# A change to a kernel

A Trainium2 kernel in Tile. Each change is traced through the code before it is run; then its result is given, and at the end why.

## The inputs

From the reference program:

~~~python
D_MODEL = 1024
BATCH = 1
SEQ = 512
DEPTH = 2
HEAD_DIM = 64
ROPE_THETA = 500000.0
ROPE_FRAC = 4
QBLK = 128
EPS = 1e-6
DIFF_HEADS = 4
DIFF_DC = HEAD_DIM // 2
DIFF_DV = HEAD_DIM
MLSTM_HEADS = 4
MLSTM_DQK = HEAD_DIM
MLSTM_DV = HEAD_DIM
MLSTM_CHUNK = 64
CONV_W = 4
SB_HEADS = 4
SB_D = HEAD_DIM
DSA_HEADS = 4
DSA_D = HEAD_DIM
IDX_HEADS = 8
IDX_D = 32
DSA_TOPK_MAX = 256
N_BRANCH = 4
BRANCH_W = 4 * HEAD_DIM
D_FF = 2816
N_IN = sum(w for _, w in IN_COLS)
kernel_name = "hybrid_gated_diff_mlstm_stickbreak_dsa"
_drawn_inputs = setup_inputs
def setup_inputs(seed: int = 0) -> dict:
    key = jax.random.key(seed)
    ks = jax.random.split(key, 24)
    nrm = lambda k, shape, s: jax.random.normal(k, shape, jnp.float32) * s
    gain = lambda k, shape: 1.0 + 0.01 * jax.random.normal(k, shape, jnp.float32)
    ml_w = 2 * MLSTM_HEADS * MLSTM_DQK
    i_bias = nrm(ks[10], (DEPTH, MLSTM_HEADS), 0.1)
    f_bias = jnp.linspace(3.0, 6.0, MLSTM_HEADS)[None, :] + nrm(ks[11], (DEPTH, MLSTM_HEADS), 0.1)
    positions = (jnp.arange(SEQ, dtype=jnp.int32)[None, :]
                 + jax.random.randint(ks[1], (BATCH, 1), 0, 1024, dtype=jnp.int32))
    return {
        "x": nrm(ks[0], (BATCH, SEQ, D_MODEL), 1.0),
        "positions": positions,
        "ffn1_norm": gain(ks[2], (DEPTH, D_MODEL)),
        "ffn1_w_gu": nrm(ks[3], (DEPTH, D_MODEL, 2 * D_FF), D_MODEL ** -0.5),
        "ffn1_w_down": nrm(ks[4], (DEPTH, D_FF, D_MODEL), D_FF ** -0.5),
        "mix_norm": gain(ks[5], (DEPTH, D_MODEL)),
        "w_in": nrm(ks[6], (DEPTH, D_MODEL, N_IN), D_MODEL ** -0.5),
        "diff_qk_norm": gain(ks[7], (DEPTH, 2, DIFF_DC)),
        "diff_lambda": nrm(ks[8], (DEPTH, 4, DIFF_DC), 0.1),
        "diff_head_norm": gain(ks[9], (DEPTH, DIFF_DV)),
        "ml_conv_w": nrm(ks[12], (DEPTH, CONV_W, ml_w), CONV_W ** -0.5),
        "ml_conv_b": nrm(ks[13], (DEPTH, ml_w), 0.01),
        "ml_gate_bias": jnp.stack([i_bias, f_bias], axis=1),
        "ml_head_norm": gain(ks[14], (DEPTH, MLSTM_DV)),
        "dsa_qk_norm": gain(ks[15], (DEPTH, 2, DSA_D)),
        "w_branch": nrm(ks[16], (DEPTH, N_BRANCH, BRANCH_W, D_MODEL), BRANCH_W ** -0.5),
        "w_out": nrm(ks[17], (DEPTH, D_MODEL, D_MODEL), D_MODEL ** -0.5),
        "ffn2_norm": gain(ks[18], (DEPTH, D_MODEL)),
        "ffn2_w_gu": nrm(ks[19], (DEPTH, D_MODEL, 2 * D_FF), D_MODEL ** -0.5),
        "ffn2_w_down": nrm(ks[20], (DEPTH, D_FF, D_MODEL), D_FF ** -0.5),
    }
def setup_inputs(seed=0):
    import zlib
    import numpy as np
    out = dict(_drawn_inputs(seed))
    spreads = {}
    factors = {'ffn1_norm': 6.032,
     'mix_norm': 3.633,
     'diff_qk_norm': 8.0,
     'diff_head_norm': 36.435,
     'ml_conv_b': 47.793,
     'ml_head_norm': 40.606,
     'dsa_qk_norm': 8.0,
     'ffn2_norm': 8.0}
    for name, (base, spread) in spreads.items():
        noise = np.random.default_rng([zlib.crc32(name.encode()), seed]).standard_normal(out[name].shape)
        drawn = base * np.exp(spread * noise) if base else spread * noise
        out[name] = __import__('jax').numpy.asarray(drawn.astype(out[name].dtype))
    for name, factor in factors.items():
        out[name] = (out[name] * factor).astype(out[name].dtype)
    return out
~~~

## The kernel

This version passes the check below. Parts that the changes do not touch are left out, as marked.

~~~python
import math
from collections import deque
from contextlib import ExitStack, nullcontext
from types import SimpleNamespace
import concourse.bass as bass
import concourse.tile as tile
from concourse import mybir
from concourse._compat import with_exitstack
F32 = mybir.dt.float32
FR = mybir.dt.float32r
BF = mybir.dt.bfloat16
I32 = mybir.dt.int32
AF = mybir.ActivationFunctionType
OP = mybir.AluOpType
AX = mybir.AxisListType
PSUM = bass.MemoryType.PSUM
P = 128
T = 512
NT = T // P
D = 1024
KD = D // P
DEPTH = 2
FF = 2816
FJ = FF // P
FPARTS = ((0, 8), (8, 16), (16, 22))
# ... lines 26 to 38 left out
NCONST = _off
NKEEP = CB["ones"][0]
COLS = ("inv32", "inv64", "sgn32", "sgn64", "rot32", "rot64", "nrot32", "nrot64", "eps", "half", "zero", "mone")
SB = {}
_off = 0
for _n, _w in (("n1", 8), ("nm", 8), ("n2", 8), ("dgq", 1), ("dgk", 1), ("dhg", 1), ("mhg", 1), ("sgq", 1),
               ("sgk", 1), ("cw", 16), ("cb", 4), ("gb", 8), ("lam", 128)):
    SB[_n] = (_off, _w)
    _off += _w
NSMALL = _off
A_TILES = ("sq0", "sk0", "sq1", "sk1", "ki", "iq0", "iq1", "fq0", "fk0", "fq1", "fk1", "dq0", "dq1", "kv",
           "mq0", "mq1", "mk0", "mk1", "mo0", "mo1")
AI = {n: i for i, n in enumerate(A_TILES)}
V_GROUPS = ("f", "s", "m")
IDX_US, SB_US, DIFF_US, ML_US, DSA_US = 1.89, 2.64, 3.5, 3.96, 4.46
FIRST_US, LAST_US, WEIGH_US, NORM_US, SPREAD_US, STACK_US = 7.92, 5.41, 3.0, 2.88, 9.2, 9.84
# ... lines 55 to 61 stand in the diff
def trunk_kernel(ctx, tc, xT, pos, consts, small, wgu1, wdn1, wgu2, wdn2, wia, wig, wiv, wbr, wout, out,
                 depth=DEPTH, stages=("ffn1", "mix", "ffn2"), dbg=None):
    nc = tc.nc
    cpool = ctx.enter_context(tc.tile_pool(name="const", bufs=1))
    spool = ctx.enter_context(tc.tile_pool(name="split", bufs=1))
    wpool = ctx.enter_context(tc.tile_pool(name="weights", bufs=1))
    gpool = ctx.enter_context(tc.tile_pool(name="gemm", bufs=GB, space=PSUM))
    V, S, PE, G = nc.vector, nc.scalar, nc.tensor, nc.gpsimd
    def f32(ap):
        return ap.bitcast(F32)
    def split(src, hi, lo, scale=None):
        if scale is None:
            S.activation(hi, src, AF.Copy)
            V.tensor_sub(lo, src, f32(hi))
        else:
            S.activation(hi, src, AF.Copy, scale=scale)
            V.scalar_tensor_tensor(lo, src, scale, f32(hi), op0=OP.mult, op1=OP.subtract)
    clock, issued = [0.0], deque()
    def mm(out, a, b, start, stop):
        ins = PE.matmul(out, a, b, start=start, stop=stop, skip_group_check=True)
        issued.append((clock[0], ins.ins))
        clock[0] += max(math.prod(b.shape[1:]) * (4 if b.dtype == F32 else 1), 256) / 2400
    def flip(out, a, p=0):
        n = p + a.shape[0]
        PE.transpose(out, a, C("ident")[p:n, p:n])
        clock[0] += 0.11
    def mm3(ps, ah, al, bh, bl, start, stop):
# ... lines 89 to 110 stand in the diff
    xh = [spool.tile([P, T], FR, name=f"xh{i}") for i in range(KD)]
    xl = [spool.tile([P, T], FR, name=f"xl{i}") for i in range(KD)]
    sms = []
    for l in range(depth):
        t = cpool.tile([P, NSMALL], F32, name=f"small{l}")
        sms.append(t)
    def C(name):
        o, w = CB[name]
# ... lines 119 to 122 left out
    def sm(l, name, i=None):
        o, w = SB[name]
        return sms[l][:, o:o + w] if i is None else sms[l][:, o + i:o + i + 1]
    def resident():
        pool = ExitStack()
        xp = pool.enter_context(tc.tile_pool(name="resid", bufs=1, side="right", reuse_waits="tile"))
        x[:] = [xp.tile([P, T], F32, name=f"x{i}") for i in range(KD)]
        return pool
    sums = {}
    def open_sums():
        sums["pool"] = ExitStack()
# ... lines 134 to 141 stand in the diff
    def rsqrt_columns(ps, n, v, y, t, eps=EPS):
        if isinstance(eps, float):
            V.tensor_scalar(v, ps[:, :n], eps, None, op0=OP.add)
        else:
            V.tensor_add(v, ps[:, :n], eps)
        V.tensor_scalar(y.bitcast(I32), v.bitcast(I32), -0.5, float(0x5F3759DF), op0=OP.mult, op1=OP.add)
        for c in (3.0, 12.0, 768.0):
            V.tensor_mul(t, v, y)
            V.tensor_mul(t, t, y)
            V.scalar_tensor_tensor(y, t, -c, y, op0=OP.add, op1=OP.mult)
    def rms_rows(psum):
        v, y, t = [cpool.tile([P, NT], F32, name="rms" + i) for i in "vyt"]
        ps = psum()
        for i in range(NT):
            mm(ps[:, i:i + 1], sums["sum"][:, i * P:(i + 1) * P], C("mean")[:, 0:1], i == 0, True)
        rsqrt_columns(ps, NT, v, y, t)
        r = cpool.tile([P, T], F32, name="rrow")
        spread(r.rearrange("p (t f) -> p t f", t=NT), y[:, :, None], P)
        yield
        ps = psum()
        for i in range(NT):
            flip(ps[:, i * P:(i + 1) * P], r[:, i * P:(i + 1) * P])
        S.activation(r, ps, AF.Copy, scale=-1 / 8192)
        yield r
# ... lines 166 to 179 stand in the diff
                hid = {}
                def hidden(j, pg, pu):
                    t = fp.tile([P, T], F32, name="t", bufs=2)
                    u = fp.tile([P, T], F32, name="u", bufs=2)
                    V.tensor_mul(t, pg, r)
                    S.activation(t, t, AF.Silu)
                    V.tensor_mul(u, pu, r)
                    V.tensor_mul(u, u, t)
                    hh = fp.tile([P, T], FR, name=f"hh{j - j0}")
                    hl = fp.tile([P, T], FR, name=f"hl{j - j0}")
                    split(u, hh, hl)
                    hid[j] = (hh, hl)
                if pi == 1 and wgu is wgu1 and l == 0:
                    setup()
                for j in range(j0, j1):
                    wg, wu = gu_tile(j, 0), gu_tile(j, 1)
                    pg = gpool.tile([P, T], F32, name="g")
                    pu = pp.tile([P, T], F32, name="u", bufs=2)
                    if j == 0:
                        for k in range(KD):
                            gu_mm(pg, wg, k, k == 0, k == KD - 1)
# ... lines 201 to 223 stand in the diff
                            nc.sync.dma_start(out[i * P:(i + 1) * P, :], x[i])
                        else:
                            epilogue(i, next_gain(i))
                            if spill:
                                nc.sync.dma_start(xd[i * P:(i + 1) * P, :], x[i])
    def rotary(rp):
        pi = rp.tile([P, T], I32, name="pi")
        nc.sync.dma_start(pi, pos.to_broadcast([P, T]))
        pf = rp.tile([P, T], F32, name="pf")
        V.tensor_copy(pf, pi)
        for d in (32, 64):
            ang = rp.tile([P, T], F32, name="ang", bufs=2)
            V.tensor_scalar(ang, pf, col(f"inv{d}"), None, op0=OP.mult)
            k = rp.tile([P, T], F32, name="k", bufs=2)
            V.tensor_scalar(k, ang, 1.0 / (2.0 * math.pi), ROUND, op0=OP.mult, op1=OP.add)
            V.tensor_scalar(k, k, -ROUND, None, op0=OP.add)
            for part in TWO_PI:
                V.scalar_tensor_tensor(ang, k, -part, ang, op0=OP.mult, op1=OP.add)
            V.tensor_scalar(ang, ang, -math.pi, math.pi, op0=OP.max, op1=OP.min)
            V.tensor_scalar(k, ang, math.pi / 2, -2 * math.pi, op0=OP.is_gt, op1=OP.mult)
            V.scalar_tensor_tensor(k, ang, math.pi / 2, k, op0=OP.add, op1=OP.add)
            V.tensor_scalar(k, k, -math.pi, math.pi, op0=OP.max, op1=OP.min)
            c = cpool.tile([P, T], F32, name=f"cos{d}")
            s = cpool.tile([P, T], F32, name=f"sin{d}")
            S.activation(s, ang, AF.Sin)
            S.activation(c, k, AF.Sin)
            V.tensor_scalar(s, s, col(f"sgn{d}"), None, op0=OP.mult)
            V.tensor_scalar(c, c, col(f"rot{d}"), col(f"nrot{d}"), op0=OP.mult, op1=OP.add)
            cos[d], sin[d] = c, s
# ... lines 253 to 266 stand in the diff
                        if c:
                            normalize(k, y[4 + k % 4], gain(k), r)
                        elif k == 2:
                            rms = rms_rows(psT)
                            next(rms)
                        elif k == KD - 2:
                            r = next(rms)
                    for i in range(c, c + 2):
                        V.scalar_tensor_tensor(y[i], pss[i - c], 0.125 if A_TILES[i][:2] == "sq" else 1.0, r,
                                               op0=OP.mult, op1=OP.mult)
# ... lines 277 to 310 stand in the diff
            return ap[b * w:(b + 1) * w]
        def blk(i, n=P):
            return slice(i * P, i * P + n)
        tasks, units, done, unit, before = [], [], {}, [None], [None]
        issued.clear()
        live = {"z": 0, "a": 0, "o": 0, "ot": 0, "norm": 0}
        def spawn(gen, key=None):
            tasks.append(SimpleNamespace(due=clock[0], cond=None, gen=gen, key=key))
        def resume(task):
# ... lines 320 to 322 left out
            try:
                with tc.issue_after(before[0]) if before[0] else nullcontext():
                    w = next(task.gen)
            except StopIteration as e:
                tasks.remove(task)
                if task.key:
                    done[task.key] = e.value
# ... lines 330 to 334 left out
        def fill():
            if unit[0] is None:
                u = next((u for u in units if all(n in done for n in u.needs) and (not u.z or live["z"] < 3)), None)
                if u is None:
# ... lines 339 to 342 left out
            if next(unit[0], "end") == "end":
                unit[0] = None
            return True
        def run():
            while tasks or units or unit[0]:
                able = [t for t in tasks if t.cond is None or t.cond()]
                due = [t for t in able if t.due <= clock[0]]
                if due:
                    resume(min(due, key=lambda t: t.due))
                elif not fill():
                    resume(min(able, key=lambda t: t.due))
        def get(key):
            yield lambda: key in done
            return done[key]
        def need(name):
# ... lines 358 to 362 left out
            return (yield from get(name))
        def take(what, n):
            yield lambda: live[what] <= n - 1
            live[what] += 1
        def push(name, gen, needs=(), z=0):
            units.append(SimpleNamespace(name=name, gen=gen, needs=needs, z=z))
        def proj_steps(w, ps):
            for k in range(KD):
                mm3(ps, *w(k * P), xh[k], xl[k], k == 0, k == KD - 1)
# ... lines 372 to 378 stand in the diff
            func = func or (lambda z, ps: S.activation(z, ps, AF.Copy, scale=scale))
            with tc.high_priority(offset=EVPRI):
                rest = func(z, ps)
            if callable(rest):
                rest()
            if after:
                spawn(after(z), name)
            else:
                done[name] = z
        def push_proj(name, needs=(), dst=None, **kw):
            push(name, proj_unit(name, dst=dst, **kw), needs, int(dst is None))
        def v_unit(name):
            g = V_GROUPS.index(name)
            vt = mp.tile([P, NT, 4, 128], FR, name="vf" if name == "f" else "vh")
            vh, vl = vt[:, :, :, :64], vt[:, :, :, 64:]
            if name == "m":
                V.tensor_scalar(vl.rearrange("p t h c -> p (t h) c"),
                                f32(onesr[:, :64])[:, None, :].to_broadcast([P, 16, 64]), 1.0, None, op0=OP.mult)
# ... lines 397 to 403 stand in the diff
                    for t in range(NT):
                        o = pss[t // 2][:, 256 * (t % 2):256 * (t % 2) + 256]
                        mm(o, xh[k][:, blk(t)], hi, k == 0 and t % 2 == 0, False)
                        mm(o, xh[k][:, blk(t)], lo, False, False)
                        mm(o, xl[k][:, blk(t)], hi, False, k == KD - 1)
                    if k < KD - 1:
                        yield
            with tc.high_priority(offset=EVPRI):
                for i in range(2):
# ... lines 413 to 431 stand in the diff
                    mm3(ps, *bw((2 * (n % 2) + k) * P), *done["o_" + name][k], k == 0, k == 1)
# ... lines 433 to 440 stand in the diff
        def push_branch(name, pairs, *needs):
            for i in pairs:
                push(f"{name}{i}", branch_unit(name, i), ("o_" + name, *needs))
        def head_norm(z, w, g, n=P, eps=EPS, squares=None, wait=NORM_US):
            yield from take("norm", 2)
            t, nh = squares or tmp()[:n], n // w
            if squares is None:
                S.activation(t, z, AF.Square)
            yield wait
            ps = psT()
            for i in range(NT):
                mm(ps[:, i * nh:(i + 1) * nh], t[:, blk(i)], C(f"bo{w}")[:n, :n:w], i == 0, True)
            v, u, r = [mp.tile([P, NT * nh], F32, name="hn" + i, bufs=2) for i in "vur"]
# ... lines 454 to 457 left out
            ps = psT()
            for i in range(NT):
                flip(ps[:n, blk(i)], e[:, i * n:(i + 1) * n])
            V.scalar_tensor_tensor(z, z, g[:n], ps[:n], op0=OP.mult, op1=OP.mult)
            live["norm"] -= 1
        def rope(z, d, n=P):
            t, half = tmp()[:n], d // 8
            V.stream_shuffle(t, z, [i + half if i < half else i - half if i < 2 * half else i for i in range(32)])
            G.tensor_mul(z, z, cos[d][:n])
# ... lines 467 to 474 left out
        def hilo(z):
            h, lo = stk(), stk()
            split(z, h, lo)
            return h, lo
        def stack(h, lo, b, order):
            st = stk()
            for i, part in enumerate(order):
                nc.sync.dma_start(f32(st[32 * i:32 * i + 32, :]), f32((h, lo)[part][32 * b:32 * b + 32, :]))
            return st
        def both(z):
            st = [stk(), stk()]
            for i in range(2):
                S.activation(rows(st[i], i), rows(z, i), AF.Copy)
                V.tensor_sub(rows(st[i], 1 - i), rows(z, i), f32(rows(st[i], i)))
            return st
        def twice(z):
            out = []
            for st in hilo(z):
                o = stk()
# ... lines 494 to 496 left out
                out.append((st, o))
            return list(zip(*out))
        def halves(*names):
            parts = []
            for n, how in names:
                parts.append(how((yield from need(n))))
# ... lines 503 to 505 left out
            return parts
        def tanh_half(z, src):
            S.activation(z, src, AF.Tanh, scale=0.5)
            return z
        def silu_conv(ti):
            def func(c, ps):
                z = tmp()
                S.activation(z, ps, AF.Copy)
                S.activation(c, ps, AF.Identity, scale=sm(l, "cw", 4 * ti + 3), bias=sm(l, "cb", ti))
                def rest():
                    for s in range(1, 4):
                        V.scalar_tensor_tensor(c[:, s:], z[:, :T - s], sm(l, "cw", 4 * ti + 3 - s), c[:, s:],
                                               op0=OP.mult, op1=OP.add)
                    tanh_half(z, c)
                    V.scalar_tensor_tensor(c, z, 1.0, c, op0=OP.add, op1=OP.mult)
                return rest
            return func
        def exps(ps, n):
            mx = mp.tile([P, 2], F32, name="mx", bufs=4)
            V.reduce_max(mx[:, 0:1], ps[:, :n], axis=AX.X, negate=True)
            p = tmp("p", 3)
            S.activation(p[:, :n], ps[:, :n], AF.Exp, bias=mx[:, 0:1], accum_out=mx[:, 1:2])
# ... lines 528 to 530 left out
        def new_a():
            yield from take("a", 2)
            return mp.tile([P, 1280], F32, name="a", bufs=2)
        weighing = []
        def weigh(*args):
            me = object()
            weighing.append(me)
            spawn(weigh_steps(me, *args))
        def weigh_steps(me, a, v, h, finish):
            parts = {}
            def turn(j):
                n = T - j * P
                pt = psT()
                for t in range(j, NT):
                    flip(pt[:, blk(t - j)], a[:, aoff(t) + j * P:aoff(t) + j * P + P])
                ah, al = tmp("rh", 2, FR), tmp("rl", 2, FR)
                split(pt[:, :n], ah[:, :n], al[:, :n])
                parts[j] = ah[:, :n], al[:, :n]
            def add(j):
                mm(acc[:, j * P:], v[:, j, h], parts[j][0], j == 0, False)
                mm(acc[:64, j * P:], v[:, j, h, :64], parts[j][1], False, True)
            yield LAST_US
            yield lambda: weighing[0] is me
# ... lines 554 to 567 left out
            weighing.pop(0)
        def gather(ot, hh, acc):
            t = tmp()[:64]
            S.activation(t, acc[64:], AF.Copy)
            V.tensor_add(rows(ot, hh), acc[:64], t)
        def output(name, pr, ot, scale=None):
            yield from take("o", 2)
            oo = tmp("oh", 2, FR), tmp("ol", 2, FR)
            split(ot, *oo, scale)
# ... lines 577 to 579 left out
            outs.append(oo)
# ... lines 581 to 586 left out
        own = {"sq0", "sk0", "sq1", "sk1", "mq0"}
# ... lines 588 to 590 left out
        for n, s in (("dgq", 32 ** -0.5), ("dgk", 1.0), ("sgq", 0.125), ("sgk", 1.0), ("dhg", 1.0 - lam_init),
                     ("mhg", 0.5)):
            gains[n] = mp.tile([P, 1], F32, name=n)
            V.tensor_scalar(gains[n], sm(l, n), -s / 8192, None, op0=OP.mult)
        def sparse_kv(z):
            yield KV_US
            ps = psT()
            for t in range(NT):
                flip(ps[:, t * 64:t * 64 + 64], z[64:, blk(t)], 64)
            v = mp.tile([P, NT, 128], FR, name="dv")
            split(ps[:, :256].rearrange("p (t c) -> p t c", t=NT), v[:, :, :64], v[:, :, 64:])
            yield from head_norm(z[:64], 64, gains["sgk"], 64)
            k = rope(z[:64], 64, 64)
            kh, kl = stk(), stk()
            for i in (0, 64):
                S.activation(kh[i:i + 64], k, AF.Copy)
# ... lines 607 to 614 left out
        push_proj("ki", dst=y[4], after=lambda z: turned(z, 32))
        push_proj("iq0", dst=y[5], after=turned)
        push_proj("iq1", dst=y[6], after=turned)
        push_proj("mq0", dst=y[7], func=silu_conv(0))
        push("vf", v_unit("f"))
        for n, i in (("mk0", 2), ("mq1", 1), ("mk1", 3)):
            push_proj(n, func=silu_conv(i))
        push_branch("sb", (0,))
        push("vm", v_unit("m"), ("o_sb",))
        push_branch("sb", (1,))
# ... lines 625 to 644 left out
        def index_parts():
# ... lines 646 to 650 left out
            parts = []
# ... lines 652 to 661 left out
        def index():
            kst, parts, sts = yield from get("index_parts")
# ... lines 664 to 699 left out
        def gating():
# ... lines 701 to 744 left out
            for j in range(NT):
# ... lines 746 to 758 left out
                split(nm[:, :T - j * P], mst[i:i + 4, c], mst[i + 32:i + 36, c])
                yield GATE_US
            V.tensor_add(mrow, mrow, arow[1])
            S.activation(mrow, mrow, AF.Exp, scale=-1.0)
            V.tensor_scalar(est, f32(selr[:, 0]), 0.0, None, op0=OP.mult)
            split(mrow, est[0:4], est[32:36])
        def stick_breaking():
            spawn(halves(("sq0", both), ("sk0", twice)), "sb0")
            sv, _ = yield from need("vs")
            for pr in range(2):
                qs, ks = yield from get(f"sb{pr}")
                for hh in range(2):
# ... lines 771 to 773 left out
                    for t in range(NT):
                        n = P * (t + 1)
                        ps = psS()
# ... lines 777 to 783 left out
                        S.activation(b[:, :n - 1], th[:, 1:n], AF.Identity, bias=col("half"), scale=-0.5)
                        back = b[:, :n - 1][:, ::-1]
                        V.tensor_tensor_scan(back, back, back, 1.0, op0=OP.mult, op1=OP.bypass)
                        V.scalar_tensor_tensor(a[:, aoff(t):aoff(t) + n], th[:, :n], 1.0, b[:, :n], op0=OP.add,
                                               op1=OP.mult)
# ... lines 789 to 791 left out
                    weigh(a, sv, 2 * pr + hh, two_heads("sb", pr, hh, ot, 0.5))
        def two_heads(name, pr, hh, ot, scale=None):
            def finish(acc):
                gather(ot, hh, acc)
                if hh:
                    spawn(output(name, pr, ot, scale))
            return finish
        def stacks(h):
# ... lines 800 to 808 left out
        def differential():
            lamt = mp.tile([P, 4], F32, name="lamt")
            for i in range(2):
                t_ = mp.tile([P, 32], F32, name="lp", bufs=2)
                lp = sm(l, "lam")
                V.tensor_mul(t_, lp[:, 64 * i:64 * i + 32], lp[:, 64 * i + 32:64 * i + 64])
                V.reduce_sum(lamt[:, i:i + 1], t_, axis=AX.X)
            S.activation(lamt[:, :2], lamt[:, :2], AF.Exp)
            V.tensor_sub(lamt[:, 2:3], lamt[:, 1:2], lamt[:, 0:1])
            V.tensor_scalar(lamt[:, 2:3], lamt[:, 2:3], -lam_init, None, op0=OP.add)
            fv, _ = yield from need("vf")
            for h in range(4):
                pr, hh = divmod(h, 2)
                qs, ks = yield from get(f"stk{h}")
                if h < 3:
                    spawn(stacks(h + 1), f"stk{h + 1}")
                a = yield from new_a()
                if hh == 0:
                    epss = mp.tile([P, NT, 2], F32, name="epss", bufs=2)
                for t in range(NT):
                    n = P * (t + 1)
                    es = []
                    for c in range(2):
                        ps = psS()
                        mm(ps[:, :n], qs[c][:, blk(t)], ks[c][:, :n], True, True)
                        mm(ps[:, blk(t)], identb, mqk, False, True)
                        es.append(exps(ps, n))
                    (p0, s0), (p1, s1) = es
                    e = epss[:, t, hh:hh + 1]
                    V.tensor_scalar(e, s0, s0, EPS, op0=OP.mult, op1=OP.mult)
                    V.reciprocal(s1, s1)
                    V.tensor_scalar(s1, s1, s0, lamt[:, 2:3], op0=OP.mult, op1=OP.mult)
                    V.scalar_tensor_tensor(a[:, aoff(t):aoff(t) + n], p1[:, :n], s1, p0[:, :n], op0=OP.mult, op1=OP.add)
# ... lines 842 to 854 left out
        def mlstm():
            yield from get("gated")
            mv, mvl = yield from need("vm")
            yield lambda: not weighing
            for h in range(4):
                pr, hh = divmod(h, 2)
                if hh == 0:
                    qs, ks = yield from get(f"ml{pr}")
                    ot = yield from new_ot()
                    den = tmp("p", 3)
                else:
                    spawn(*((stacks(0), "stk0") if pr else (halves(("mq1", twice), ("mk1", both)), "ml1")))
                acc = psA()
                last = None
                for j in range(NT):
                    n = T - j * P
                    pm = psS()
# ... lines 872 to 875 left out
                    S.activation(dw[:, :n], pm[:, :n], AF.Exp, bias=ab[:, 0, j, h:h + 1])
                    ps = psS()
                    for part in range(2):
                        mm(ps[:, :n], ks[hh][:, blk(j)], qs[hh][part][:, j * P:], part == 0, part == 1)
                    V.scalar_tensor_tensor(dw[:, :n], ps[:, :n], 0.03125, dw[:, :n], op0=OP.mult, op1=OP.mult)
                    if last:
                        ml_add(acc, mv, mvl, h, *last)
                    last = j, tmp("rh", 2, FR), tmp("rl", 2, FR)
                    split(dw[:, :n], last[1][:, :n], last[2][:, :n])
                    yield ML_US
                ml_add(acc, mv, mvl, h, *last)
                S.activation(rows(ot, hh), acc[:64], AF.Copy)
                S.activation(rows(den, hh), acc[64:], AF.Abs)
                if hh:
                    spawn(ml_rest(pr, ot, den), f"mlo{pr}")
            yield from get("mlo1")
# ... lines 892 to 896 left out
        def ml_rest(pr, ot, den):
            yield DEN_US
            ps = psT()
# ... lines 900 to 902 left out
            S.activation(t, ot, AF.Square)
            S.activation(den, den, AF.Square, scale=EPS ** 0.5)
            V.tensor_add(t, t, den)
            done[f"den{pr}"] = True
            yield from head_norm(ot, 64, gains["mhg"], eps=0.0, squares=t, wait=REST_US)
            zo = yield from need(f"mo{pr}")
            V.scalar_tensor_tensor(ot, zo, 1.0, ot, op0=OP.add, op1=OP.mult)
            live["z"] -= 1
            yield from output("ml", pr, ot)
        def sparse():
            kh, kl, dv = yield from need("kv")
            spawn(halves(("dq0", both)), "dsa0")
            yield from get("selected")
            for h in range(4):
                pr, hh = divmod(h, 2)
                if hh == 0:
                    (qs,) = yield from get(f"dsa{pr}")
                elif pr == 0:
                    spawn(halves(("dq1", both)), "dsa1")
                a = yield from new_a()
                for t in range(NT):
                    n = P * (t + 1)
                    ps = psS()
# ... lines 926 to 930 left out
                    S.activation(a[:, aoff(t):aoff(t) + n], p[:, :n], AF.Copy, scale=rs)
# ... lines 932 to 934 left out
                weigh(a, dv, 0, two_heads("dsa", pr, hh, ot))
        def heads():
            yield from stick_breaking()
            yield from index()
            done["index"] = True
            spawn(select(), "selected")
            yield from mlstm()
            yield from differential()
# ... lines 943 to 948 stand in the diff
    def setup():
        with tc.tile_pool(name="rot", bufs=1, reuse_waits="tile") as rp:
            more = rp.tile([P, NCONST - NKEEP], F32, name="more")
            nc.sync.dma_start(more, consts[:, NKEEP:])
            def M(name):
                o, w = CB[name]
                return more[:, o - NKEEP:o - NKEEP + w]
            V.tensor_copy(identb, C("ident"))
            for dst, src in ((mqk, "m_qk"), (mkq, "m_kq"), (mstrict, "m_strict"), (onesr, "ones")):
                V.tensor_copy(dst, M(src))
            V.tensor_copy(selr, M("sel").rearrange("p (i c) -> p i c", i=2))
            V.tensor_copy(selpr, M("selp"))
            rotary(rp)
    first = {"ffn1": "n1", "mix": "nm", "ffn2": "n2"}
    seq = [(l, st) for l in range(depth) for st in stages]
    open_sums()
    xpool = resident()
    with tc.high_priority(offset=2 * WPRI):
        t = cpool.tile([1, 1], F32, name="warm")
        V.memset(t, 0.0)
# ... lines 969 to 985 stand in the diff
        def gain(i, nl=nl, ns=ns):
            return sm(nl, first[ns], i)
        if st == "mix":
            xpool = mix(l, xpool, lambda i: sm(l, first[st], i), gain, last)
        else:
            w = (wgu1, wdn1) if st == "ffn1" else (wgu2, wdn2)
            ffn(l, *w, gain, last, not last and ns == "mix")
    xpool.close()
    sums["pool"].close()
def pack_consts():
# ... lines 996 to 1021 left out
    for d in (32, 64):
        half = d // 8
        m = i % d
        inv = np.asarray(INV[half], f)
        cols[:, COLS.index(f"inv{d}")] = np.where(m < 2 * half, inv[m % half], 0.0)
        cols[:, COLS.index(f"sgn{d}")] = np.where(m < half, -1.0, np.where(m < 2 * half, 1.0, 0.0))
        cols[:, COLS.index(f"rot{d}")] = m < 2 * half
        cols[:, COLS.index(f"nrot{d}")] = m >= 2 * half
    cols[:, COLS.index("eps")] = EPS
    cols[:, COLS.index("half")] = 0.5
# ... lines 1032 to 1037 left out
def pack(inputs):
# ... lines 1039 to 1041 left out
    out = {"xT": a["x"][0].T, "pos": a["positions"].reshape(1, T).astype(np.int32), "consts": pack_consts()}
    sm = np.zeros((DEPTH, P, NSMALL), f)
    def put(name, arr):
        o, w = SB[name]
        sm[:, :, o:o + w] = arr
# ... lines 1047 to 1051 left out
    put("n1", feats(a["ffn1_norm"]))
# ... lines 1053 to 1064 left out
    out["small"] = sm
    for n in "12":
        w = a[f"ffn{n}_w_gu"].reshape(DEPTH, KD, P, 2, FJ, P)
        out[f"wgu{n}"] = w.transpose(0, 4, 3, 2, 1, 5).reshape(DEPTH, FJ, 2, P, KD * P)
        w = a[f"ffn{n}_w_down"].reshape(DEPTH, FJ, P, KD, P)
        out[f"wdn{n}"] = w.transpose(0, 3, 2, 1, 4).reshape(DEPTH, KD, P, FJ * P)
# ... lines 1071 to 1077 left out
    cols["ki"] = np.concatenate([cols[n] for n in ("ik", "iw", "mi", "mf")] + [cols["iq"][:, :, :80]], axis=2)
    cols["kv"] = np.concatenate([cols["dk"], cols["dv"]], axis=2)
    cols["mq"], cols["mk"] = cols["mqk"][:, :, :256], cols["mqk"][:, :, 256:]
    def ktiles(m):
        return m.reshape(DEPTH, KD, P, -1, P).transpose(0, 3, 2, 1, 4).reshape(DEPTH, -1, P, KD * P)
    def a_tile(n):
        return cols[n] if n in cols else cols[n[:-1]][:, :, int(n[-1]) * P:(int(n[-1]) + 1) * P]
    out["wia"] = ktiles(np.concatenate([a_tile(n) for n in A_TILES], axis=2))
    out["wig"] = ktiles(cols["gates"])
    def group(*names):
        m = np.concatenate([cols[n] for n in names], axis=2)
        return m.reshape(DEPTH, KD, P, -1).transpose(0, 2, 1, 3)
    out["wiv"] = np.stack([group(n + "v") for n in V_GROUPS], axis=1).reshape(DEPTH, 3, P, KD * 256)
    w = a["w_branch"].reshape(DEPTH, 4, 2, P, 2, 4, P)
    out["wbr"] = w.transpose(0, 1, 4, 3, 5, 2, 6).reshape(DEPTH, 4, 2, P, 1024)
    w = a["w_out"].reshape(DEPTH, KD, P, KD, P)
    out["wout"] = w.transpose(0, 3, 2, 1, 4).reshape(DEPTH, KD, P, KD * P)
    return {k: np.ascontiguousarray(v) for k, v in out.items()}
_ORDER = ["xT", "pos", "consts", "small", "wgu1", "wdn1", "wgu2", "wdn2", "wia", "wig", "wiv", "wbr", "wout"]
def kernel(**inputs):
# ... lines 1098 to 1103 left out
    for name in _ORDER:
        arr = packed[name]
        arrays[f"in_{name}_dram"] = arr
        args.append(nc.dram_tensor(f"in_{name}_dram", arr.shape, mybir.dt.from_np(arr.dtype),
                                   kind="ExternalInput").ap())
    args.append(nc.dram_tensor("out_0_dram", (D, T), F32, kind="ExternalOutput").ap())
# ... lines 1110 to 1113 left out
~~~

## The check

Each version is built for the chip and then run in the instruction-level simulator with its race detector on. The run must end, and the outputs must be finite and agree with the reference within bounds. A version can fail by a data race, a semaphore race, a deadlock, NaN or inf, wrong values, a read of memory that it has not written, or a refusal by the build. The simulator fills memory that was never written with NaN and refuses most reads of bytes that still belong to an earlier tile. Tile gives a tile its slot at its first write; tiles of one tag take their slots in the order in which the code first writes them, while other ready work may be reordered; a deadlock over slots is found when the kernel is built.

## Change 1, to the kernel above

~~~diff
--- before.py
+++ after.py
@@ -55,7 +55,7 @@
 GATE_US, SELECT_US, HALF_US, DEN_US, REST_US, KV_US, OUT_US = 0.7, 6.29, 6.75, 1.24, 8.76, 1.49, 1.0
 LEAD_US = 0.19
 WPRI, EVPRI = 400, 3000
-WBUFS, RAW, TMPS, STK = 5, 2, 4, 17
+WBUFS, RAW, TMPS, STK = 3, 2, 4, 16
 GB, SB_, TB, AB = 3, 2, 2, 1
 BRANCH = {"diff": 0, "ml": 1, "sb": 2, "dsa": 3}
 @with_exitstack
@@ -89,22 +89,60 @@
         mm(ps, ah, bh, start, False)
         mm(ps, ah, bl, False, False)
         mm(ps, al, bh, False, stop)
-    def weights(src, n):
-        parts = []
+    def getter(w):
+        return lambda c, n=P: (w[:, 0, c:c + n], w[:, 1, c:c + n])
+    def w_tile():
+        return wpool.tile([P, 2, 1024], FR, name="w", bufs=WBUFS)
+    def weights(src, n, key=None, c=0):
         with tc.high_priority(offset=WPRI):
+            if key in ready:
+                w = w_tile()
+                nc.sync.dma_start(f32(w[:, :, :n]), ready[key][:, :, c:c + n])
+                return getter(w)
             raw = wpool.tile([P, 1024], F32, name="w_raw", bufs=RAW)
             nc.sync.dma_start(raw[:, :n], src)
-            for c in range(0, n, 512):
-                e = min(c + 512, n)
-                hi = wpool.tile([P, 512], FR, name="w_hi", bufs=WBUFS)
-                lo = wpool.tile([P, 512], FR, name="w_lo", bufs=WBUFS)
-                S.activation(hi[:, :e - c], raw[:, c:e], AF.Copy)
-                V.tensor_sub(lo[:, :e - c], raw[:, c:e], f32(hi[:, :e - c]))
-                parts.append((hi, lo))
-        def get(c, n=P):
-            hi, lo = parts[c // 512]
-            return hi[:, c % 512:c % 512 + n], lo[:, c % 512:c % 512 + n]
-        return get
+            w = w_tile()
+            S.activation(w[:, 0, :n], raw[:, :n], AF.Copy)
+            V.tensor_sub(w[:, 1, :n], raw[:, :n], f32(w[:, 0, :n]))
+        return getter(w)
+    ready = {}
+    def ahead(l):
+        for i in range(4):
+            yield ("ia", l, i), wia[l, i]
+        for g, n in ((1, 1), (None, 0), (0, 1)):
+            if n:
+                for c in range(2):
+                    yield ("iv", l, g, c), wiv[l, g, :, c * 1024:(c + 1) * 1024]
+            else:
+                for n in ("ki", "iq0", "iq1", "mq0"):
+                    yield ("ia", l, AI[n]), wia[l, AI[n]]
+        for n in ("mk0", "mq1", "mk1"):
+            yield ("ia", l, AI[n]), wia[l, AI[n]]
+        for b in (BRANCH["sb"], BRANCH["ml"]):
+            for half in range(2):
+                yield ("br", l, b, half), wbr[l, b, half]
+                for i in range(4 * half, 4 * half + 4):
+                    yield ("ig", l, b * KD + i), wig[l, b * KD + i]
+            if b == BRANCH["sb"]:
+                for c in range(2):
+                    yield ("iv", l, 2, c), wiv[l, 2, :, c * 1024:(c + 1) * 1024]
+                for n in ("mo0", "fq0", "fk0", "mo1", "fq1", "fk1", "kv", "dq0", "dq1"):
+                    yield ("ia", l, AI[n]), wia[l, AI[n]]
+    def split_ahead(fp, l):
+        out = None
+        for key, src in ahead(l):
+            raw = fp.tile([P, 1024], F32, name="a_raw", bufs=2)
+            nc.sync.dma_start(raw, src)
+            w = fp.tile([P, 2, 1024], FR, name="a_w", bufs=2)
+            S.activation(w[:, 0], raw, AF.Copy)
+            V.tensor_sub(w[:, 1], raw, f32(w[:, 0]))
+            if out:
+                nc.sync.dma_start(ready[out[0]], f32(out[1]))
+            ready[key] = tc.dram_tile([P, 2, 1024], F32, name="_".join(map(str, key)))
+            out = key, w
+            yield
+        nc.sync.dma_start(ready[out[0]], f32(out[1]))
+        yield
     cst = cpool.tile([P, NKEEP], F32, name="cst")
     xd = tc.dram_tile([D, T], F32, name="xd")
     x = []
@@ -134,8 +172,9 @@
         p = sums["pool"].enter_context(tc.tile_pool(name="sums", bufs=1, side="right", reuse_waits="tile"))
         sums["sum"], sums["tmp"] = [p.tile([P, T], F32, name=f"rsum{i}") for i in range(2)]
     def epilogue(i, gain):
-        S.activation(xh[i], x[i], AF.Copy, scale=gain)
-        V.scalar_tensor_tensor(xl[i], x[i], gain, f32(xh[i]), op0=OP.mult, op1=OP.subtract)
+        split(x[i], xh[i], xl[i], gain)
+        squares(i)
+    def squares(i):
         S.activation(sums["tmp" if i else "sum"], x[i], AF.Square)
         if i:
             G.tensor_add(sums["sum"], sums["sum"], sums["tmp"])
@@ -166,14 +205,16 @@
     def spread(dst, src, n):
         S.activation(dst, src.to_broadcast([*src.shape[:-1], n]), AF.Copy)
     def normalize(i, z, gain, r):
-        G.tensor_mul(z, x[i], r)
-        split(z, xh[i], xl[i], gain)
+        V.scalar_tensor_tensor(z, x[i], gain, r, op0=OP.mult, op1=OP.mult)
+        split(z, xh[i], xl[i])
     def ffn(l, wgu, wdn, next_gain, last, spill):
         with (tc.tile_pool(name="ffn", bufs=1, reuse_waits="tile") as fp,
               tc.tile_pool(name="ffn_ps", bufs=1, space=PSUM, reuse_waits="tile") as pp):
             r = None
+            steps = split_ahead(fp, l) if wgu is wgu1 else iter(())
+            late = wgu is wgu1 and l == 0
             def gu_tile(j, g):
-                return weights(wgu[l, j, g], 1024)
+                return early.pop(0) if early else weights(wgu[l, j, g], 1024)
             def gu_mm(ps, w, k, start, stop):
                 mm3(ps, *w(k * P), xh[k], xl[k], start, stop)
             for pi, (j0, j1) in enumerate(FPARTS):
@@ -201,23 +242,36 @@
                             gu_mm(pu, wu, k, k == 0, k == KD - 1)
                         first = pg, pu
                         continue
+                    if j == 1:
+                        rms = rms_rows(lambda: pp.tile([P, T], F32, name="s", bufs=1))
                     for k in range(KD):
                         gu_mm(pg, wg, k, k == 0, k == KD - 1)
-                    if j == 1:
-                        rms = rms_rows(lambda: pp.tile([P, T], F32, name="s", bufs=1))
+                        if late and j == 2 and k == 2:
+                            r = next(rms)
+                            hidden(0, *first)
+                            hidden(1, *second)
+                    if j == 1 and not late:
                         next(rms)
                     for k in range(KD):
                         gu_mm(pu, wu, k, k == 0, k == KD - 1)
-                        if j == 1 and k == KD - 3:
+                        if j == 1 and late and k == 4:
+                            next(rms)
+                        if j == 1 and not late and k == KD - 3:
                             r = next(rms)
                             hidden(0, *first)
-                    hidden(j, pg, pu)
+                    if late and j == 1:
+                        second = pg, pu
+                    else:
+                        hidden(j, pg, pu)
+                    if j > 2:
+                        next(steps, None)
                 n = j1 - j0
                 for i in range(KD):
                     w = weights(wdn[l, i, :, j0 * P:j1 * P], n * P)
                     ps = pp.tile([P, T], F32, name="d", bufs=2)
                     for k in range(n):
                         mm3(ps, *w(k * P), *hid[j0 + k], k == 0, k == n - 1)
+                    next(steps, None)
                     V.scalar_tensor_tensor(x[i], ps, 0.5, x[i], op0=OP.mult, op1=OP.add)
                     if pi == len(FPARTS) - 1:
                         if last:
@@ -253,14 +307,16 @@
     cos, sin = {}, {}
     def mix(l, xpool, gain, next_gain, last):
         yp = tc.tile_pool(name="y", bufs=1, reuse_waits="tile")
-        with yp as yp:
+        with yp as yp, tc.tile_pool(name="stacks", bufs=1, reuse_waits="tile") as kp:
             y = [yp.tile([P, T], F32, name=f"y{i}") for i in range(KD)]
             with tc.tile_pool(name="mix_ps", bufs=1, space=PSUM, reuse_waits="tile") as pp:
                 def psT():
                     return pp.tile([P, T], F32, name="T", bufs=TB)
+                def psS():
+                    return pp.tile([P, T], F32, name="S", bufs=SB_)
                 for c in range(0, 4, 2):
-                    ws = [weights(wia[l, c + i], 1024) for i in range(2)]
-                    pss = [gpool.tile([P, T], F32, name="g") for i in range(2)]
+                    ws = [weights(wia[l, c + i], 1024, ("ia", l, c + i)) for i in range(2)]
+                    pss = [psS() if c else gpool.tile([P, T], F32, name="g") for i in range(2)]
                     for k in range(KD):
                         for w, ps in zip(ws, pss):
                             mm3(ps, *w(k * P), xh[k], xl[k], k == 0, k == KD - 1)
@@ -277,34 +333,34 @@
                 xpool.close()
                 sums["pool"].close()
                 with tc.tile_pool(name="mix", bufs=1, reuse_waits="tile") as mp:
-                    mixers(l, y, mp, pp, psT)
+                    ys = mixers(l, y, mp, kp, pp, psT, psS)
             open_sums()
             xpool = resident()
-            with tc.tile_pool(name="yo", bufs=1, reuse_waits="tile") as op_:
-                yh = [op_.tile([P, T], FR, name=f"yh{i}") for i in range(KD)]
-                yl = [op_.tile([P, T], FR, name=f"yl{i}") for i in range(KD)]
-                for i in range(KD):
-                    nc.sync.dma_start(x[i], xd[i * P:(i + 1) * P, :])
-                    split(y[i], yh[i], yl[i], 0.5)
-                for i in range(KD):
-                    w = weights(wout[l, i], 1024)
-                    ps = gpool.tile([P, T], F32, name="g")
-                    for k in range(KD):
-                        mm3(ps, *w(k * P), yh[k], yl[k], k == 0, k == KD - 1)
-                    V.tensor_add(x[i], ps, x[i])
-                    if last:
-                        nc.sync.dma_start(out[i * P:(i + 1) * P, :], x[i])
-                    else:
-                        epilogue(i, next_gain(i))
+            for i in range(KD):
+                nc.sync.dma_start(x[i], xd[i * P:(i + 1) * P, :])
+            jobs = [[i, weights(wout[l, i], 1024), gpool.tile([P, T], F32, name="g")] for i in range(2)]
+            steps = [(j, k) for j in jobs for k in range(KD - 2)] + [(j, k) for k in (KD - 2, KD - 1) for j in jobs]
+            def more():
+                yield from steps
+                for i in range(2, KD):
+                    j = i, weights(wout[l, i], 1024), gpool.tile([P, T], F32, name="g")
+                    yield from ((j, k) for k in range(KD))
+            for (i, w, ps), k in more():
+                mm3(ps, *w(k * P), *ys[k], k == 0, k == KD - 1)
+                if k < KD - 1:
+                    continue
+                V.tensor_add(x[i], ps, x[i])
+                if last:
+                    nc.sync.dma_start(out[i * P:(i + 1) * P, :], x[i])
+                else:
+                    epilogue(i, next_gain(i))
         return xpool
-    def mixers(l, y, mp, pp, psT):
+    def mixers(l, y, mp, kp, pp, psT, psS):
         lam_init = 0.8 - 0.6 * math.exp(-0.3 * l)
         def tmp(name="tmp", bufs=TMPS, dt=F32, n=T):
             return mp.tile([P, n], dt, name=name, bufs=bufs)
         def stk():
-            return mp.tile([P, T], FR, name="stk", bufs=STK)
-        def psS():
-            return pp.tile([P, T], F32, name="S", bufs=SB_)
+            return kp.tile([P, T], FR, name="stk", bufs=STK)
         def psA():
             return pp.tile([P, T], F32, name="A", bufs=AB)
         def rows(ap, b, w=64):
@@ -372,7 +428,7 @@
                 if k < KD - 1:
                     yield
         def proj_unit(name, scale=1.0, dst=None, after=None, func=None):
-            w = weights(wia[l, AI[name]], 1024)
+            w = weights(wia[l, AI[name]], 1024, ("ia", l, AI[name]))
             ps = gpool.tile([P, T], F32, name="g")
             yield from proj_steps(w, ps)
             z = tmp("z", 3) if dst is None else dst
@@ -397,7 +453,7 @@
                 vl = mp.tile([P, NT, 4, 64], FR, name="vl")
             pss = [gpool.tile([P, T], F32, name="g") for i in range(2)]
             for c in range(2):
-                w = weights(wiv[l, g, :, c * 1024:(c + 1) * 1024], 1024)
+                w = weights(wiv[l, g, :, c * 1024:(c + 1) * 1024], 1024, ("iv", l, g, c))
                 for kk in range(4):
                     k = 4 * c + kk
                     hi, lo = w(kk * 256, 256)
@@ -413,19 +469,20 @@
                     t2 = slice(2 * i, 2 * i + 2)
                     split(pss[i].rearrange("p (t h c) -> p t h c", t=2, h=4), vh[:, t2], vl[:, t2])
             done["v" + name] = vt, vl
-        started = []
+        started, ys = [], {}
         def branch_unit(name, pair):
             b = BRANCH[name]
             for i in (2 * pair, 2 * pair + 1):
                 half, n = divmod(i, 4)
-                w = weights(wig[l, b * KD + i], 1024)
+                w = weights(wig[l, b * KD + i], 1024, ("ig", l, b * KD + i))
                 ps = gpool.tile([P, T], F32, name="g")
                 yield from proj_steps(w, ps)
                 g = tmp("gate", 2)
                 with tc.high_priority(offset=EVPRI):
                     tanh_half(g, ps)
                 if n % 2 == 0:
-                    bw = weights(wbr[l, b, half, :, 512 * (n // 2):512 * (n // 2) + 512], 512)
+                    o = 512 * (n // 2)
+                    bw = weights(wbr[l, b, half, :, o:o + 512], 512, ("br", l, b, half), o)
                 yield
                 ps = gpool.tile([P, T], F32, name="g")
                 for k in range(2):
@@ -433,8 +490,11 @@
                 with tc.high_priority(offset=EVPRI):
                     V.scalar_tensor_tensor(g if i in started else y[i], g, 1.0, ps, op0=OP.add, op1=OP.mult)
                     if i in started:
-                        G.tensor_add(y[i], y[i], g)
+                        (V if b == BRANCH["dsa"] else G).tensor_add(y[i], y[i], g)
                 started.append(i)
+                if started.count(i) == len(BRANCH):
+                    ys[i] = stk(), stk()
+                    split(y[i], *ys[i], 0.5)
                 if i % 2 == 0:
                     yield
             live["o"] -= 0.5
@@ -943,6 +1003,7 @@
             yield from sparse()
         spawn(heads())
         run()
+        return ys
     identb, mqk, mkq, mstrict = [cpool.tile([P, P], BF, name=n) for n in ("identb", "mqk", "mkq", "mstrict")]
     onesr = cpool.tile([P, P], FR, name="onesr")
     selr, selpr = cpool.tile([P, 2, 512], FR, name="selr"), cpool.tile([P, 256], FR, name="selpr")
@@ -969,17 +1030,31 @@
         S.activation(t, t, AF.Silu)
         nc.sync.dma_start(sms[0], small[0])
         nc.sync.dma_start(x[0], xT[:P, :])
+        idle = xl[KD - 1].bitcast(BF)[:, :T]
+        V.memset(idle, 0.0)
+        ps = gpool.tile([P, T], F32, name="g")
+        for i in range(8):
+            PE.matmul(ps, idle[:, :P], idle, start=True, stop=True, skip_group_check=True)
+    ws = [w_tile() for g in range(2)]
+    with tc.tile_pool(name="first", bufs=1, reuse_waits="tile") as rp:
+        raws = [rp.tile([P, 1024], F32, name=f"raw{g}") for g in range(2)]
+        for i in range(KD):
+            if i:
+                nc.sync.dma_start(x[i], xT[i * P:(i + 1) * P, :])
+            if i % 2 == 0:
+                c = slice(i * P, i * P + 256)
+                for g in range(2):
+                    nc.sync.dma_start(raws[g][:, c], wgu1[0, 0, g, :, c])
+            split(x[i], xh[i], xl[i], sm(0, "n1", i))
+            if i % 2 == 0:
+                for w, raw in zip(ws, raws):
+                    split(raw[:, c], w[:, 0, c], w[:, 1, c])
     for i in range(KD):
-        if i:
-            nc.sync.dma_start(x[i], xT[i * P:(i + 1) * P, :])
-        epilogue(i, sm(0, first[stages[0]], i))
-        if stages[0] == "mix":
-            nc.sync.dma_start(xd[i * P:(i + 1) * P, :], x[i])
+        squares(i)
+    early = [getter(w) for w in ws]
     nc.sync.dma_start(cst, consts[:, :NKEEP])
     for l in range(1, depth):
         nc.sync.dma_start(sms[l], small[l])
-    if stages[0] == "mix":
-        setup()
     for si, (l, st) in enumerate(seq):
         last = si == len(seq) - 1
         nl, ns = (0, st) if last else seq[si + 1]
~~~

### Trace

1. The hunks in order.
- Constants: WBUFS 5→3, STK 17→16.
- `weights`: one tag "w" of [P,2,1024] replaces w_hi and w_lo, and there is a new read path through `ready[key]`.
- `ahead`/`split_ahead`: new; tags a_raw and a_w (2 bufs each), plus DRAM tiles.
- `epilogue`: split into `split` and `squares`.
- `normalize`: moves from G to V, with the gain folded in.
- `ffn`: `early`, `late`, `steps`; PSUM tags g, u, s, d.
- `mix`: pool "stacks" opened outside; `psS` moved; the second pair uses tag S.
- Output stage: reads `ys` in place of yh/yl.
- Units: keys added to the `weights` calls, the y add goes to V for dsa, and `ys[i]` is written at the fourth branch.
- Start: warm-up matmuls, and the first two gate/up weights loaded piecewise.

2. Space. w_hi and w_lo took 2 KiB each × 5 = 20 KiB; w takes 8 KiB × 3 = 24 KiB. In ffn, a_raw 2 × 4 KiB and a_w 2 × 8 KiB add 24 KiB. The other terms of the total are partly hidden, so no sum is formed.

3. Slots of tag "w", 3 in all. Do any code orders hold four?
- `branch_unit` with n even takes w(i), then bw. Then i+1 takes the third slot, and w(i)'s readers are already issued by then.
- The output stage holds two jobs, and `steps` ends both in code before i=2. i=2 takes the third.
- `early` holds two, and j=0 pops both. At j=1 the reads of the j=0 tiles precede in code.
No cycle shows.

4. PSUM in `ffn`: g 3 + u 2 + s 1 + d 2 = 8 banks. With `late`, j=0 and j=1 keep pg and pu. j=2 takes the third g slot. At k==2 `r = next(rms)`, `hidden(0)` and `hidden(1)` are written, and only afterwards does the first `gu_mm(pu,...)` of j=2 write the u slot. The readers come before that write in code, so it closes. In `mix`, g 3 + T 2 + S 2 + A 1 = 8.

5. `rms_rows` is a generator, so creating it earlier runs nothing. For `late`, the first `next` comes at j=1, k==4 of pu, and the second at j=2. `psum()` is called twice on a one-buffer tag; `rsqrt_columns` has read the first tile before the second is written. `cst` is loaded before `ffn`. Closed by `nc.sync.dma_start(cst, ...)` ahead of the stage loop.

6. Warm-up: `idle` is a bf16 view of xl[7], zeroed in full over the 512 columns used, and both operands are bf16. The result in ps is never read. `split(x[7], xh[7], xl[7], ...)` later rewrites xl[7] in tracked order.

7. First weights: for i = 0,2,4,6, columns i·128 to i·128+256 of both raws are loaded and then split into w[:,0,c] and w[:,1,c]. The last trip ends at 1024, so all columns are covered. `sm(0,"n1",i)` reads sms[0], whose DMA was issued earlier and is tracked.

8. `normalize`: z = x·gain·r, then an unscaled split. Before, z = x·r and the split multiplied by gain. The hi and lo values are equal up to rounding. The operands are two SBUF tensors and one [P,1] scalar, legal on V.

9. `split_ahead`: who writes `ready[key]`, and when? One trip loads raw, splits it to w, and stores the previous pair with `nc.sync.dma_start(ready[out[0]], f32(out[1]))`. It then registers its own key with `ready[key] = tc.dram_tile(...)`, sets `out = key, w` and yields. So a key enters `ready` one step before its bytes are stored. Trip 1: key 1 registered, nothing stored. Trip 2: key 1 stored, key 2 registered. Trip N: key N−1 stored, key N registered. Does the generator reach its closing store?

10. Count of keys from `ahead(l)`:
- four ia: 4
- iv g=1: 2 → 6
- ki, iq0, iq1, mq0: 4 → 10
- iv g=0: 2 → 12
- mk0, mq1, mk1: 3 → 15
- sb: 2·(1+4) = 10 → 25
- iv g=2: 2 → 27
- nine ia: 9 → 36
- ml: 10 → 46
Storing the last one needs a 47th `next`.

11. Count of `next(steps, None)` calls. `if j > 2` covers j = 3..21: 5 in the first part (3..7), 8 in the second, 6 in the third, so 19. The down loop makes one call per i: 8 × 3 parts = 24. The total is 43. The rest of `ffn`, printed lines and hunks together, holds no further `next` on `steps` and no drain after the loops.

12. So after 43 calls the generator is suspended at its 43rd yield. Keys 1..42 are stored and key 43 is registered without a store. In the ml part, 37 is br half 0, 38..41 are ig 8..11 (b=1, KD=8), 42 is br half 1, and 43 is `("ig", l, 12)`. Keys 44..46 are absent from `ready` and would take the raw path safely. Key 43 would not: `if key in ready` is true.

13. Is `("ig", l, 12)` read? `branch_unit("ml", 2)` runs i=4 and calls `weights(wig[l, b*KD+i], 1024, ("ig", l, b*KD+i))` with 8+4=12. The line that pushes ml pair 2 is left out. However, the output stage reads `*ys[k]` for k=4, and `ys[4]` is set only when `started.count(4) == len(BRANCH)`, i.e. 4. Four branches must therefore run i=4, one of them ml. The read is `nc.sync.dma_start(f32(w[:, :, :n]), ready[key][:, :, c:c+n])` from a DRAM tile with no writer.

14. Could something else write that tile? Only two lines write `ready[...]`, both inside `split_ahead`. The next layer's call builds a new generator with keys of its own l, so the l=0 tile stays unwritten, and layer 1 repeats the fault.

15. Remaining places. The `ys` tiles number 8 × 2 = 16 stk slots against STK 16. They are written as the fourth branch completes, when the mixers' stacks have been read, provided dsa comes last; its push is left out. The second pair's use of S precedes the mixers' use in code. The move of the y add from G to V is legal: both operands are SBUF.

16. Weighing: step 12 holds on every schedule, since it is a count in Python control flow. Stack slots at step 15 are a lesser, unseen risk. The forecast is a read of the DRAM tile for `("ig", 0, 12)`, which was never written. If that read were let through, its NaN fill would spread through the gate of ml feature tile 4, but the unwritten read is met first.

Verdict before the run: it reads memory that it has not written, or goes out of bounds (chance of passing: 6 in 100).

### Result

The version produced NaN or inf.

~~~text
NonfiniteError: ig_0_12_2843 has 262144 nan elements, 100%
~~~

## Trying a fix

Steps 9 to 14 already found this fault. `ig_0_12` is key `("ig", 0, 12)`, the 43rd of 46, registered at the last of 43 `next` calls; 262144 is P · 2 · 1024, the whole tile, hence 100%. The suffix 2843 is likely a tile counter. A drain inside `ffn` stores all keys.

~~~diff
--- before.py
+++ after.py
@@ -281,4 +281,6 @@
                             if spill:
                                 nc.sync.dma_start(xd[i * P:(i + 1) * P, :], x[i])
+            for _ in steps:
+                pass
     def rotary(rp):
         pi = rp.tile([P, T], I32, name="pi")
~~~

The drain runs trips 44 to 46 and the closing store, so every registered key has its bytes stored while `fp` is open; in the second ffn `steps` is empty. It takes no new slot: a_raw and a_w keep two buffers each. The extra risk is small. What the first fault may hide is larger: 16 `ys` tiles against STK 16, the order of the left-out pushes, and the values of the output stage. Chance of passing: 87 in 100.

The patched version passed the check.

The run confirms that, with the drain, the check meets no tile left unstored; the patched version was not run on a chip. The patch cures the fault. What it gives up is placement: the last three loads and splits and the last four stores, of keys 43 to 46, are written after the down loops, not between their matmuls. Another place to mend is `ready[key] = tc.dram_tile(...)`, which could be moved to the store itself.

## Why change 1 failed

The rule that decides the case comes from the code: a tile that `ready` offers must have been stored before `weights` looks it up, because `if key in ready` tests the entry and not the bytes. Before the change `weights` always loaded `src` and split `raw`, so no such read existed. A chip would be harmed too: the gate weights would be whatever that DRAM held.

The trace in hindsight. The cause was found; steps 9 to 13 decided it, and their counts of 46 keys, 43 calls and key 43 hold. The forecast named the unwritten read, and the message reports that same tile as NaN.

Step 16 said "the unwritten read is met first", and the message agrees, since it names the DRAM tile and no gate tile. Only the verdict's kind of failure differs: the report is a NonfiniteError over the tile's NaN fill, not a read of unwritten memory.

The doubt of step 15, 16 `ys` tiles against STK 16, rested on the left-out dsa push. The patched version has the same stacks and passed, so that doubt is settled for the check. The space total left open in step 2 is settled likewise.

To carry over. When a generator registers an item one step before it stores it, count its yields against every `next` call, including the one for the closing store, and check that nothing looks up the item still pending.
